# Accumulator clear and the "added" counters in the expert and overflow loops

A Trainium2 kernel in raw Bass, reviewed for correctness before it was run.

## The reference

~~~python
import math
import jax, jax.numpy as jnp
from jax import lax
import numpy as np
D_MODEL = 1024
BATCH = 1
SEQ = 256
DEPTH = 1
DEC_BATCH = 8
DEC_SEQ = 4
PAST_LEN = 2048
PAGE_SIZE = 128
GLA_HEADS = 4
GLA_DK = D_MODEL // 8
GLA_DV = D_MODEL // 4
GLA_QK = GLA_HEADS * GLA_DK
GLA_VW = GLA_HEADS * GLA_DV
GLA_GATE_RANK = 16
GLA_TAU = 16.0
GLA_CHUNK = 64
GDN_HEADS = 8
GDN_DK = D_MODEL // 8
GDN_DV = D_MODEL // 8
GDN_QK = GDN_HEADS * GDN_DK
GDN_VW = GDN_HEADS * GDN_DV
GDN_CONV = 4
GDN_CONV_DIM = 2 * GDN_QK + GDN_VW
GDN_CHUNK = 64
IN_SPLITS = (GLA_QK, GLA_QK, GLA_VW, GLA_VW, GLA_GATE_RANK,
             GDN_CONV_DIM, GDN_VW, GDN_HEADS, GDN_HEADS, D_MODEL, D_MODEL)
D_IN = 2 * GLA_QK + 2 * GLA_VW + GLA_GATE_RANK + GDN_CONV_DIM + GDN_VW + 2 * GDN_HEADS + 2 * D_MODEL
N_GROUPS = 4
EXPERTS_PER_GROUP = 4
D_EXPERT = D_MODEL // 2
TOP_K = 2
N_MOD = 6
NORM_EPS = 1e-6
L2_EPS = 1e-6
kernel_name = 'hybrid_gla_gdn_hmoe_adaln_step'
def _rms_norm(x, w):
    xf = x.astype(jnp.float32)
    y = xf * lax.rsqrt(jnp.mean(xf * xf, axis=-1, keepdims=True) + NORM_EPS)
    return (y * w.astype(jnp.float32)).astype(x.dtype)
def _l2norm(x):
    return x * lax.rsqrt(jnp.sum(x * x, axis=-1, keepdims=True) + L2_EPS)
def _split(x, sizes):
    out, off = [], 0
    for s in sizes:
        out.append(x[..., off:off + s])
        off += s
    return out
def _to_chunks(x, C):
    B, T, H = x.shape[:3]
    x = x.reshape((B, T // C, C, H) + x.shape[3:])
    return x.transpose((1, 0, 3, 2) + tuple(range(4, x.ndim)))
def _from_chunks(o):
    N, B, H, C, d = o.shape
    return o.transpose(1, 0, 3, 2, 4).reshape(B, N * C, H, d)
def _gla_chunked(q, k, v, log_a, S0):
    C = math.gcd(q.shape[1], GLA_CHUNK)
    causal = jnp.tril(jnp.ones((C, C), dtype=bool))
    def step(S, inp):
        qc, kc, vc, gc = inp
        b = jnp.cumsum(gc, axis=2)
        diff = b[:, :, :, None, :] - b[:, :, None, :, :]
        dec = jnp.exp(jnp.where(causal[:, :, None], diff, -jnp.inf))
        A = jnp.einsum('bhtd,bhsd,bhtsd->bhts', qc, kc, dec)
        o = (jnp.einsum('bhtd,bhdv->bhtv', qc * jnp.exp(b), S)
             + jnp.einsum('bhts,bhsv->bhtv', A, vc))
        b_last = b[:, :, -1:, :]
        S = (jnp.exp(b_last[:, :, 0, :, None]) * S
             + jnp.einsum('bhsd,bhsv->bhdv', kc * jnp.exp(b_last - b), vc))
        return S, o
    S, o = lax.scan(step, S0, (_to_chunks(q, C), _to_chunks(k, C), _to_chunks(v, C), _to_chunks(log_a, C)))
    return _from_chunks(o), S
def _gdn_chunked(q, k, v, log_g, beta, S0):
    C = math.gcd(q.shape[1], GDN_CHUNK)
    dv = v.shape[-1]
    incl = jnp.tril(jnp.ones((C, C), dtype=bool))
    strict = jnp.tril(jnp.ones((C, C), dtype=bool), k=-1)
    def step(S, inp):
        qc, kc, vc, gc, bc = inp
        b = jnp.cumsum(gc, axis=-1)
        diff = b[..., :, None] - b[..., None, :]
        dec = jnp.exp(jnp.where(incl, diff, -jnp.inf))
        kb = kc * bc[..., None]
        L = jnp.where(strict, jnp.einsum('bhtd,bhsd->bhts', kb, kc) * dec, 0.0)
        rhs = jnp.concatenate([vc * bc[..., None], kb * jnp.exp(b)[..., None]], axis=-1)
        X = lax.linalg.triangular_solve(L, rhs, left_side=True, lower=True, unit_diagonal=True)
        u, w = X[..., :dv], X[..., dv:]
        v_new = u - jnp.einsum('bhtd,bhdv->bhtv', w, S)
        attn = jnp.einsum('bhtd,bhsd->bhts', qc, kc) * dec
        o = (jnp.einsum('bhtd,bhdv->bhtv', qc * jnp.exp(b)[..., None], S)
             + jnp.einsum('bhts,bhsv->bhtv', attn, v_new))
        b_last = b[..., -1:]
        S = (jnp.exp(b_last)[..., None] * S
             + jnp.einsum('bhsd,bhsv->bhdv', kc * jnp.exp(b_last - b)[..., None], v_new))
        return S, o
    S, o = lax.scan(step, S0, (_to_chunks(q, C), _to_chunks(k, C), _to_chunks(v, C),
                               _to_chunks(log_g, C), _to_chunks(beta, C)))
    return _from_chunks(o), S
def _causal_conv(x, buf, w):
    T = x.shape[1]
    xp = jnp.concatenate([buf.astype(x.dtype), x], axis=1)
    y = xp[:, 0:T] * w[0]
    for j in range(1, GDN_CONV):
        y = y + xp[:, j:j + T] * w[j]
    return jax.nn.silu(y), xp[:, -(GDN_CONV - 1):]
def _mixer(h, S_gla, S_gdn, conv_buf, w_in, w_gla_a2, b_gla_a, gla_norm_w, w_conv,
           gdn_A_log, gdn_dt_bias, gdn_norm_w, w_out):
    f32 = jnp.float32
    B, T, _ = h.shape
    proj = h @ w_in
    qa, ka, va, ga, ra, qkv_b, zb, beta_raw, a_raw, gate_a, gate_b = _split(proj, IN_SPLITS)
    q = qa.reshape(B, T, GLA_HEADS, GLA_DK).astype(f32) * GLA_DK ** -0.5
    k = ka.reshape(B, T, GLA_HEADS, GLA_DK).astype(f32)
    v = va.reshape(B, T, GLA_HEADS, GLA_DV).astype(f32)
    log_a = jax.nn.log_sigmoid((ra @ w_gla_a2 + b_gla_a).astype(f32)) / GLA_TAU
    log_a = log_a.reshape(B, T, GLA_HEADS, GLA_DK)
    o, S_gla = _gla_chunked(q, k, v, log_a, S_gla.astype(f32))
    o_a = _rms_norm(o, gla_norm_w).reshape(B, T, GLA_VW) * jax.nn.silu(ga.astype(f32))
    qkv, conv_buf = _causal_conv(qkv_b, conv_buf, w_conv)
    qb, kb, vb = _split(qkv, (GDN_QK, GDN_QK, GDN_VW))
    q = _l2norm(qb.reshape(B, T, GDN_HEADS, GDN_DK).astype(f32)) * GDN_DK ** -0.5
    k = _l2norm(kb.reshape(B, T, GDN_HEADS, GDN_DK).astype(f32))
    v = vb.reshape(B, T, GDN_HEADS, GDN_DV).astype(f32)
    beta = jax.nn.sigmoid(beta_raw.astype(f32))
    log_g = -jnp.exp(gdn_A_log.astype(f32)) * jax.nn.softplus(a_raw.astype(f32) + gdn_dt_bias.astype(f32))
    o, S_gdn = _gdn_chunked(q, k, v, log_g, beta, S_gdn.astype(f32))
    o_b = _rms_norm(o, gdn_norm_w).reshape(B, T, GDN_VW) * jax.nn.silu(zb.astype(f32))
    merged = jax.nn.sigmoid(gate_a.astype(f32)) * o_a + jax.nn.sigmoid(gate_b.astype(f32)) * o_b
    return merged.astype(h.dtype) @ w_out, S_gla, S_gdn, conv_buf
def _moe(h, w_gr, b_gr, w_er, b_er, w_g, w_u, w_d):
    f32 = jnp.float32
    B, T, D = h.shape
    M = B * T
    hf = h.reshape(M, D)
    gp = jax.nn.softmax((hf @ w_gr).astype(f32) + b_gr.astype(f32), axis=-1)
    g_w, g_idx = lax.top_k(gp, 1)
    el = ((hf @ w_er).astype(f32) + b_er.astype(f32)).reshape(M, N_GROUPS, EXPERTS_PER_GROUP)
    el = jnp.take_along_axis(el, g_idx[:, :, None], axis=1)[:, 0]
    e_w, e_idx = lax.top_k(jax.nn.softmax(el, axis=-1), TOP_K)
    e_w = e_w / jnp.sum(e_w, axis=-1, keepdims=True)
    within = jnp.einsum('mk,mke->me', e_w, jax.nn.one_hot(e_idx, EXPERTS_PER_GROUP, dtype=f32))
    comb = ((jax.nn.one_hot(g_idx[:, 0], N_GROUPS, dtype=f32) * g_w)[:, :, None]
            * within[:, None, :]).astype(h.dtype)
    out = jnp.zeros_like(hf)
    for g in range(N_GROUPS):
        a = jnp.einsum('md,edf->mef', hf, w_g[g])
        u = jnp.einsum('md,edf->mef', hf, w_u[g])
        hid = jax.nn.silu(a) * u * comb[:, g, :, None]
        out = out + jnp.einsum('mef,efd->md', hid, w_d[g])
    return out.reshape(B, T, D)
def _trunk(x, c, st_gla, st_gdn, st_conv, params):
    (w_ada, b_ada, norm1_w, w_in, w_gla_a2, b_gla_a, gla_norm_w, w_conv, gdn_A_log, gdn_dt_bias,
     gdn_norm_w, w_out, norm2_w, w_group_router, b_group_router, w_expert_router, b_expert_router,
     w_exp_gate, w_exp_up, w_exp_down, final_norm_w) = params
    new_gla, new_gdn, new_conv = [], [], []
    cs = jax.nn.silu(c)
    for l in range(DEPTH):
        mod = (cs @ w_ada[l] + b_ada[l]).reshape(c.shape[0], N_MOD, D_MODEL)[:, :, None, :]
        shift1, scale1, gate1, shift2, scale2, gate2 = [mod[:, i] for i in range(N_MOD)]
        h = _rms_norm(x, norm1_w[l]) * (1 + scale1) + shift1
        y, sg, sd, cb = _mixer(h, st_gla[l], st_gdn[l], st_conv[l], w_in[l], w_gla_a2[l], b_gla_a[l],
                               gla_norm_w[l], w_conv[l], gdn_A_log[l], gdn_dt_bias[l], gdn_norm_w[l], w_out[l])
        x = x + gate1 * y
        h = _rms_norm(x, norm2_w[l]) * (1 + scale2) + shift2
        x = x + gate2 * _moe(h, w_group_router[l], b_group_router[l], w_expert_router[l],
                             b_expert_router[l], w_exp_gate[l], w_exp_up[l], w_exp_down[l])
        new_gla.append(sg)
        new_gdn.append(sd)
        new_conv.append(cb)
    return _rms_norm(x, final_norm_w), jnp.stack(new_gla), jnp.stack(new_gdn), jnp.stack(new_conv)
def setup_inputs(seed: int = 0) -> dict:
    key = jax.random.key(seed)
    ks = jax.random.split(key, 32)
    f32 = jnp.float32
    def nrm(k, shape, scale):
        return jax.random.normal(k, shape, f32) * scale
    L, D, G, E, F = DEPTH, D_MODEL, N_GROUPS, EXPERTS_PER_GROUP, D_EXPERT
    dt = jnp.exp(jax.random.uniform(ks[10], (L, GDN_HEADS), f32) * (math.log(0.1) - math.log(0.001)) + math.log(0.001))
    return {
        'x_prompt': nrm(ks[0], (BATCH, SEQ, D), 1.0),
        'x_sample': nrm(ks[1], (DEC_BATCH, DEC_SEQ, D), 1.0),
        'c_prompt': nrm(ks[2], (BATCH, D), 1.0),
        'c_sample': nrm(ks[3], (DEC_BATCH, D), 1.0),
        'state_gla': nrm(ks[4], (L, DEC_BATCH, GLA_HEADS, GLA_DK, GLA_DV), 0.5),
        'state_gdn': nrm(ks[5], (L, DEC_BATCH, GDN_HEADS, GDN_DK, GDN_DV), 0.1),
        'state_conv': nrm(ks[6], (L, DEC_BATCH, GDN_CONV - 1, GDN_CONV_DIM), 1.0),
        'w_ada': nrm(ks[7], (L, D, N_MOD * D), 0.5 * D ** -0.5),
        'b_ada': nrm(ks[8], (L, N_MOD * D), 0.02),
        'norm1_w': 1.0 + nrm(ks[9], (L, D), 0.02),
        'w_in': nrm(ks[11], (L, D, D_IN), D ** -0.5),
        'w_gla_a2': nrm(ks[12], (L, GLA_GATE_RANK, GLA_QK), GLA_GATE_RANK ** -0.5),
        'b_gla_a': nrm(ks[13], (L, GLA_QK), 0.1),
        'gla_norm_w': 1.0 + nrm(ks[14], (L, GLA_DV), 0.02),
        'w_conv': nrm(ks[15], (L, GDN_CONV, GDN_CONV_DIM), GDN_CONV ** -0.5),
        'gdn_A_log': jnp.log(jax.random.uniform(ks[16], (L, GDN_HEADS), f32, 1.0, 16.0)),
        'gdn_dt_bias': dt + jnp.log(-jnp.expm1(-dt)),
        'gdn_norm_w': 1.0 + nrm(ks[17], (L, GDN_DV), 0.02),
        'w_out': nrm(ks[18], (L, D, D), D ** -0.5),
        'norm2_w': 1.0 + nrm(ks[19], (L, D), 0.02),
        'w_group_router': nrm(ks[20], (L, D, G), D ** -0.5),
        'b_group_router': nrm(ks[21], (L, G), 0.01),
        'w_expert_router': nrm(ks[22], (L, D, G * E), D ** -0.5),
        'b_expert_router': nrm(ks[23], (L, G * E), 0.01),
        'w_exp_gate': nrm(ks[24], (L, G, E, D, F), D ** -0.5),
        'w_exp_up': nrm(ks[25], (L, G, E, D, F), D ** -0.5),
        'w_exp_down': nrm(ks[26], (L, G, E, F, D), F ** -0.5),
        'final_norm_w': 1.0 + nrm(ks[27], (D,), 0.02),
    }
def reference(x_prompt, x_sample, c_prompt, c_sample, state_gla, state_gdn, state_conv,
              w_ada, b_ada, norm1_w, w_in, w_gla_a2, b_gla_a, gla_norm_w, w_conv, gdn_A_log,
              gdn_dt_bias, gdn_norm_w, w_out, norm2_w, w_group_router, b_group_router,
              w_expert_router, b_expert_router, w_exp_gate, w_exp_up, w_exp_down, final_norm_w):
    params = (w_ada, b_ada, norm1_w, w_in, w_gla_a2, b_gla_a, gla_norm_w, w_conv, gdn_A_log,
              gdn_dt_bias, gdn_norm_w, w_out, norm2_w, w_group_router, b_group_router,
              w_expert_router, b_expert_router, w_exp_gate, w_exp_up, w_exp_down, final_norm_w)
    Bp = x_prompt.shape[0]
    zero_gla = jnp.zeros((DEPTH, Bp, GLA_HEADS, GLA_DK, GLA_DV), jnp.float32)
    zero_gdn = jnp.zeros((DEPTH, Bp, GDN_HEADS, GDN_DK, GDN_DV), jnp.float32)
    zero_conv = jnp.zeros((DEPTH, Bp, GDN_CONV - 1, GDN_CONV_DIM), x_prompt.dtype)
    y_prompt, gla_p, gdn_p, conv_p = _trunk(x_prompt, c_prompt, zero_gla, zero_gdn, zero_conv, params)
    y_sample, gla_s, gdn_s, conv_s = _trunk(x_sample, c_sample, state_gla, state_gdn, state_conv, params)
    return (y_prompt, y_sample,
            gla_p.astype(state_gla.dtype), gdn_p.astype(state_gdn.dtype), conv_p.astype(state_conv.dtype),
            gla_s.astype(state_gla.dtype), gdn_s.astype(state_gdn.dtype), conv_s.astype(state_conv.dtype))
_drawn_inputs = setup_inputs
def setup_inputs(seed=0):
    import zlib
    import numpy as np
    out = dict(_drawn_inputs(seed))
    spreads = {}
    factors = {'gla_norm_w': 8.0,
     'gdn_norm_w': 5.889,
     'norm2_w': 5.565,
     'b_group_router': 8.0,
     'b_expert_router': 41.023,
     'final_norm_w': 9.549}
    for name, (base, spread) in spreads.items():
        noise = np.random.default_rng([zlib.crc32(name.encode()), seed]).standard_normal(out[name].shape)
        drawn = base * np.exp(spread * noise) if base else spread * noise
        out[name] = __import__('jax').numpy.asarray(drawn.astype(out[name].dtype))
    for name, factor in factors.items():
        out[name] = (out[name] * factor).astype(out[name].dtype)
    return out
~~~

## The kernel before

This version passed the check below.

Parts that the change does not touch are left out, as marked.

~~~python
from contextlib import ExitStack
import numpy as np
import concourse.bass as bass
import concourse.mybir as mybir
F32 = mybir.dt.float32
ALU = mybir.AluOpType
ACT = mybir.ActivationFunctionType
AX = mybir.AxisListType.X
P = 128
D = 1024
KD = D // P
SEQ, NSEQ, DT = 256, 8, 4
TOK = SEQ + NSEQ * DT
NC9 = 1 + NSEQ
TILES = ((0, 128), (128, 128), (256, 32))
HA, DKA, DVA = 4, 128, 256
HB, DKB, DVB = 8, 128, 128
RANK = 16
TAU = 16.0
TAPS = 4
NG, EPG = 4, 4
NE = NG * EPG
DE = 512
EPS = 1e-6
CONV0 = 3088
CT = 24
XPW = 3 + SEQ + NSEQ * (3 + DT)
YW = XPW - 3
SAMP0 = 3 + SEQ
LEVELS = 7
PROJ = ([("qa", i, 128 * i) for i in range(4)] + [("ka", i, 512 + 128 * i) for i in range(4)]
# ... lines 32 to 37 left out
NPROJ = len(PROJ)
NPROJ_CV = 32
SLOTS = 64
PAIR = 2 * SLOTS
MORE = -(-(TOK - SLOTS) // PAIR)
OVER = 2 * TOK // (SLOTS + 1)
CW = 256
RING = 5
VEC = {"b_ada": (0, 48), "norm1": (48, 8), "norm2": (56, 8), "final": (64, 8), "gla_norm": (72, 2),
       "gdn_norm": (74, 1)}
NVEC = 75
def constants():
# ... lines 50 to 63 left out
    parts["iota"] = np.tile(np.arange(float(P))[None, :], (P, 1))
    r, e = np.arange(MORE * NE) // NE, np.arange(MORE * NE) % NE
    parts["over_at"] = pad((SLOTS + PAIR * r * 1.0)[:, None])
    parts["over_expert"] = pad(np.tile((1.0 * e)[:, None], (1, P)))
    parts["over_base"] = pad(np.tile((SLOTS + PAIR * r * 1.0)[:, None], (1, P)))
# ... lines 69 to 73 left out
CONST, CONST_AT = constants()
class Signals:
# ... lines 76 to 79 left out
    def sem(self, kind):
        if kind not in self.sems:
            self.sems[kind] = self.ctx.enter_context(self.nc.semaphore(kind))
# ... lines 83 to 115 left out
def _program(nc, ctx, I, O, known):
    S = Signals(nc, ctx, known)
    done, need = S.done, S.need
    mark, when = S.mark, S.when
    ARENA = 53200
    arena = ctx.enter_context(nc.sbuf_tensor("arena", [P, ARENA], F32))
# ... lines 122 to 150 left out
    TRI = (tri, tri, const("tri_s"))
    LAST = (ones, ones, const("same_s"))
    W = carve(RING, KD, CW)
    GA = carve(KD, TOK)
    QKA = carve(KD, TOK)
    GB_at = top[0]
    GB = carve(KD, TOK)
# ... lines 158 to 186 left out
    SA = carve(HA, DVA)
    SB = carve(HB, DVB)
# ... lines 189 to 194 left out
    E = carve(HB, P)
    AT = carve(HB, P)
    LT = carve(HB, P)
    Lm = carve(HB, P)
    Y = carve(HB, P)
    X_at = top[0]
    X = carve(HB, 2, P)
    R = carve(HB, P)
# ... lines 203 to 223 left out
    EW = carve(3, 2, 4096, at=mixer_only)
    yrow = carve(3, D, at=mixer_only)
    top[0] = persistent
    h2t = carve(3, D)
    acc = carve(KD, TOK)
    Dg, Dc = carve(3, 2, SLOTS), carve(3, 2, SLOTS)
    DT_ = carve(TOK)
# ... lines 231 to 240 left out
    el16 = carve(3, 16)
    sel = carve(3, NE)
    comb, rank = carve(3, NE + 2), carve(3, NE + 2)
    sel4 = carve(3, MORE * NE)
    over = carve(40)
    oneh = carve(OVER)
    expB, rankO, combO = carve(OVER), carve(3, OVER), carve(3, OVER)
    rankJ, combJ = carve(3), carve(3)
    hitE = carve(NE)
    tabf = carve(2 * OVER + 2)
    tab = carve(2 * OVER + 2).bitcast(mybir.dt.int32)
    assert top[0] <= mixer_only
    pm = [ctx.enter_context(nc.psum_tensor(f"bank{i}", [P, 512], F32)) for i in range(8)]
    T, V, A, G = nc.tensor, nc.vector, nc.scalar, nc.gpsimd
# ... lines 255 to 268 left out
    GLA_AT = {23: 0, 29: 1, 37: 2}
    GDN_AT = {47: 0, 57: 1, 67: 2}
# ... lines 271 to 279 left out
    schedule += [("ada", c) for c in range(8, 24)]
    schedule += [("merge",), ("wout",), ("norm", 2), ("router",), ("experts",), ("final",)]
    for item in schedule:
        kind, c = item[0], item[-1]
# ... lines 284 to 307 left out
    PE = [None]
# ... lines 309 to 334 left out
    def named(prefix, names):
        return {n: ctx.enter_context(nc.semaphore(f"{prefix}_{n}")) for n in names}
    STEPS = ("dispatch", "scatter_matrix", "scatter_matrix_read", "gathered", "gather_read0", "gather_read1", "gate",
             "up", "softplus_step", "softplus", "log_sigmoid", "sigmoid", "silu", "hidden", "turned", "turned_read",
             "down", "down_read0", "down_read1", "scattered", "added", "picked")
    main_sems, over_sems = named("expert", STEPS), named("overflow", STEPS)
    expert_loaded = [ctx.enter_context(nc.semaphore(f"expert_loaded{i}")) for i in range(3)]
    over_loaded = [ctx.enter_context(nc.semaphore(f"overflow_loaded{i}")) for i in range(3)]
# ... lines 343 to 353 left out
    def _(pe):
# ... lines 355 to 521 left out
        def gdn(m):
            o, n = TILES[m]
            t = f"gdn{m} "
            HG = 4
# ... lines 526 to 643 left out
                        for j in range(HG):
                            h = HG * g + j
                            last = mm(b[:, 128 * j:128 * j + 128], kem2[0:32, s % 2, 128 * h:128 * h + 128],
                                      R[0:32, h, :])
                        done(last, "gdn_products", f"gdn state product {s} {g}")
            for g in range(2):
                need(pe, t + "oN")
                b = take(4 + g, t + f"oT{g}")
                for j in range(4):
                    c = 4 * g + j
                    last = tr(b[:, 128 * j:128 * j + n], oNb[0:n, 128 * c:128 * c + 128], n)
                done(last, "gdn_products", t + f"oT{g} ready")
        def wout():
            for c in range(4):
                need(pe, loaded(("wout", c)))
                w = slot(("wout", c))
                for j in range(2):
                    d = 2 * c + j
                    if d == 0:
                        need(pe, *[f"merged {k}" for k in range(KD)])
                    b = ring_bank(f"wout{d}")
                    for k in range(KD):
                        last = mm(b[:, 0:TOK], w[:, k, 128 * j:128 * j + 128], GA[:, k, :], k == 0, k == KD - 1)
                    done(last, "projected", f"wout{d} ready", *([used(("wout", c))] if j == 1 else []))
        def router():
            need(pe, "router weights", *[f"h2 {d}" for d in range(KD)])
            b = ring_bank("router")
            for m, (o, n) in enumerate(TILES):
                for k in range(KD):
                    last = mm(b[0:n, 20 * m:20 * m + 20], hT[:, k, o:o + n], rtw[:, k, :], k == 0, k == KD - 1)
            done(last, "router_products", "router ready")
            for m, (o, n) in enumerate(TILES):
                for g in range(2):
                    b = ring_bank(f"h2t{m}{g}")
                    for c in range(4):
                        last = tr(b[0:n, 128 * c:128 * c + 128], hT[:, 4 * g + c, o:o + n], 128)
                    done(last, "transposed", f"h2t{m}{g} ready")
            need(pe, "sel4")
            b = ring_bank("rank")
            for m, (o, n) in enumerate(TILES):
                for q in range(m):
                    mm(b[0:n, NE * m:NE * m + NE], ones[:, 0:n], sel[:, q, :], q == 0, False)
                mm(b[0:n, NE * m:NE * m + NE], tri[0:n, 0:n], sel[0:n, m, :], m == 0, True)
            for m, (o, n) in enumerate(TILES):
                last = mm(b[0:MORE * NE, 64:65], sel4[0:n, m, :], ones[0:n, 0:1], m == 0, m == 2)
            done(last, "router_products", "rank ready")
            need(pe, "over flags")
            q = MORE * NE
            b = ring_bank("over")
            mm(b[0:q, 0:1], tri[0:q, 0:q], over[0:q, 0:1])
            done(mm(b[0:1, 8:9], over[0:q, 0:1], ones[0:q, 0:1]), "router_products", "over ready")
            need(pe, "one-hot")
            b = ring_bank("table")
            mm(b[:, 0:OVER], const("over_expert")[0:q, :], oneh[0:q, :])
            done(mm(b[:, 16:16 + OVER], const("over_base")[0:q, :], oneh[0:q, :]), "router_products", "table ready")
        def expert_block(i, n, loaded_sem, second):
            def products(out, lhs, kind, k, half, K):
                for x in range(2):
                    wt = EW[:, kind, x * second, :].rearrange("p (k n) -> p k n", k=K)
                    last = mm(out[SLOTS * x:SLOTS * x + SLOTS, :], lhs[:, k, SLOTS * x:SLOTS * x + SLOTS],
                              wt[:, k, 512 * half:512 * half + 512], k == 0, k == K - 1)
                return last
            pe.wait_ge(n["dispatch"], i + 1)
            for g in range(2):
                for k in range(4):
                    for m, (o, w) in enumerate(TILES):
                        last = mm(pm[g][:, PAIR * k:PAIR * k + PAIR],
                                  h2t[0:w, m, 512 * g + 128 * k:512 * g + 128 * k + 128],
                                  Dg[0:w, m].rearrange("p a b -> p (a b)"), m == 0, m == 2)
                last.then_inc(n["gathered"], 1)
            pe.wait_ge(loaded_sem[0], 16 * (i + 1))
            pe.wait_ge(n["gather_read0"], i + 1)
            for k in range(KD):
                if k == 4:
                    pe.wait_ge(n["gather_read1"], i + 1)
                last = products(pm[2], hg, 0, k, 0, KD)
            last.then_inc(n["gate"], 1)
            pe.wait_ge(n["added"], KD * i)
            for m, (o, w) in enumerate(TILES):
                last = tr(pm[4][0:PAIR, o:o + w], Dc[0:w, m].rearrange("p a b -> p (a b)"), w)
            last.then_inc(n["scatter_matrix"], 1)
            pe.wait_ge(loaded_sem[1], 16 * (i + 1))
            for k in range(KD):
                last = products(pm[3], hg, 1, k, 0, KD)
            last.then_inc(n["up"], 1)
            pe.wait_ge(n["hidden"], i + 1)
            for f in range(4):
                last = tr(pm[5][:, PAIR * f:PAIR * f + PAIR], hid[0:PAIR, 128 * f:128 * f + 128], PAIR)
            last.then_inc(n["turned"], 1)
            pe.wait_ge(loaded_sem[2], 16 * (i + 1))
            pe.wait_ge(n["turned_read"], i + 1)
            for g in range(2):
                for k in range(4):
                    last = products(pm[6 + g], hidT, 2, k, g, 4)
                last.then_inc(n["down"], 1)
            pe.wait_ge(n["down_read0"], i + 1)
            for d in range(KD):
                if d == 3:
                    pe.wait_ge(n["down_read1"], i + 1)
                if d >= 4:
                    pe.wait_ge(n["added"], KD * i + d - 3)
                last = mm(pm[4 + d % 4][:, 0:TOK], yt[0:PAIR, 128 * d:128 * d + 128], DT_[0:PAIR, :])
                last.then_inc(n["scattered"], 1)
        def experts():
            need(pe, "router done")
            with pe.Fori(0, NE // 2) as i:
                expert_block(i, main_sems, expert_loaded, 1)
            pe.wait_ge(main_sems["added"], KD * (NE // 2))
            overflow(pe, lambda j: expert_block(j, over_sems, over_loaded, 0))
        def final():
            b = ring_bank("norm3")
            for d in range(KD):
                need(pe, f"square3 {d}")
                last = mm(b[:, 0:TOK], ones, hT[:, d, :], d == 0, d == KD - 1)
            done(last, "norm_sums", "norm3 ready")
            for g in range(2):
                for m, (o, n) in enumerate(TILES):
                    need(pe, *[f"yf {4 * g + j}" for j in range(4)])
                    b = ring_bank(f"y{g}{m}")
                    for j in range(4):
                        last = tr(b[0:n, 128 * j:128 * j + 128], hT[:, 4 * g + j, o:o + n], 128)
                    done(last, "transposed", f"y{g}{m} ready")
        run(locals())
    @block.vector
    def _(dve):
        def head():
            need(dve, "c exp1", "c rows")
            done(V.scalar_tensor_tensor(csx[0:NC9, 1, :], crow[0:NC9, :], 0.0, csx[0:NC9, 0, :], ALU.min, ALU.subtract),
                 "head_by_vector", "c ls")
            need(dve, "c sig")
            done(V.tensor_tensor(crow[0:NC9, :], crow[0:NC9, :], csx[0:NC9, 1, :], ALU.mult), "head_by_vector",
                 "silu(c)")
            need(dve, "vec ready")
            V.tensor_copy(vecT[:, 0:NVEC], rb("vec")[:, 0:NVEC])
            done(V.tensor_copy(convT[:, 0:96], rb("vec")[:, 128:224]), "head_by_vector", "read vec")
            for d in range(KD):
                need(dve, f"x{d} ready")
                done(V.tensor_copy(xT[:, d, :], rb(f"x{d}")[:, 0:TOK]), "head_by_vector", f"read x{d}")
            for g in range(2):
                need(dve, f"cb{g} ready")
                done(V.tensor_copy(cbT[:, 12 * g:12 * g + 12, :],
                                   rb(f"cb{g}")[:, 0:288].rearrange("p (a b) -> p a b", b=24)),
                     "head_by_vector", f"read cb{g}")
            need(dve, "c ready")
            done(V.tensor_copy(csT, rb("c")[:, 0:KD * NC9].rearrange("p (a b) -> p a b", b=NC9)),
                 "head_by_vector", "read c")
        def ada(c):
            need(dve, f"ada{c} ready", "read vec")
            done(V.tensor_tensor(modT[:, 2 * c:2 * c + 2, :],
                                 rb(f"ada{c}")[:, 0:2 * NC9].rearrange("p (a b) -> p a b", b=NC9),
                                 bc(vecT[:, 2 * c:2 * c + 2], NC9), ALU.add),
                 "ada_by_vector", f"read ada{c}")
        def norm(i):
            base = 24 * (i - 1)
            need(dve, f"read ada{(base + 15) // 2}")
            AA = A1 if i == 1 else A2
            o, _ = VEC[f"norm{i}"]
            done(V.scalar_tensor_tensor(AA, modT[:, base + 8:base + 16, :], 1.0, bc(vecT[:, o:o + 8], NC9),
                                        ALU.add, ALU.mult), "norm_by_vector", f"A{i}")
            need(dve, f"rstd{i}", f"A{i}", f"norm{i} ready")
            for d in range(KD):
                done(V.tensor_tensor(hT[:, d, :], xT[:, d, :], rsB, ALU.mult), "norm_by_vector", f"n{i} {d}")
            for d in range(KD):
                need(dve, f"n{i} {d}")
                V.tensor_scalar(hT[:, d, 0:SEQ], hT[:, d, 0:SEQ], AA[:, d, 0:1], modT[:, base + d, 0:1], ALU.mult,
                                ALU.add)
                hs = hT[:, d, SEQ:TOK].rearrange("p (s t) -> p s t", t=DT)
                done(V.tensor_tensor(hs, hs, bc(AA[:, d, 1:NC9], DT), ALU.mult), "norm_by_vector", f"m{i} {d}")
            for d in range(KD):
                need(dve, f"m{i} {d}")
                hs = hT[:, d, SEQ:TOK].rearrange("p (s t) -> p s t", t=DT)
                done(V.tensor_tensor(hs, hs, bc(modT[:, base + d, 1:NC9], DT), ALU.add), "norm_by_vector",
                     f"h{i} {d}")
        def small():
            need(dve, "ra ready", "raT ones")
            done(V.tensor_copy(raT[0:RANK, :], rb("ra")[0:RANK, 0:TOK]), "small_by_vector", "read ra", "raT")
            need(dve, "ba ready", "ba zero", "adt")
            V.tensor_copy(ba[:, 0:2, :], rb("ba")[:, 0:32].rearrange("p (a b) -> p a b", b=16))
            done(V.tensor_copy(ba[0:32, 2, :], rb("ba")[0:32, 32:48]), "small_by_vector", "read ba")
            need(dve, "read ba")
            done(V.tensor_tensor(ba[:, :, 8:16], ba[:, :, 8:16], mid(adt[:, 1, :], 3), ALU.add), "small_by_vector",
                 "a + dt")
            need(dve, "small ln")
            V.scalar_tensor_tensor(beta, ba[:, :, 0:8], 0.0, bcum_tmp(0), ALU.min, ALU.subtract)
            done(V.scalar_tensor_tensor(gt, ba[:, :, 8:16], 0.0, bcum_tmp(1), ALU.max, ALU.add), "small_by_vector",
# ... lines 829 to 835 left out
            need(dve, "bcum ready")
            need(dve, "bcum zero")
            for m, (o, n) in enumerate(TILES):
                V.tensor_copy(bcum[0:n, m, :], rb("bcum")[0:n, 8 * m:8 * m + 8])
# ... lines 840 to 845 left out
        def step(s):
# ... lines 847 to 861 left out
            if 0 <= s4 < NPROJ:
# ... lines 863 to 886 left out
                if kind in ("gsa", "gsb"):
                    GG = GA if kind == "gsa" else GB
# ... lines 889 to 989 left out
        def gdn(m):
            o, n = TILES[m]
            t = f"gdn{m} "
            HG = 4
# ... lines 994 to 1149 left out
        def residual(d, src, gate, read, new, kind):
# ... lines 1151 to 1156 left out
            done(V.tensor_tensor(xT[:, d, SEQ:TOK], xT[:, d, SEQ:TOK], gs[:, d % 2, :], ALU.add), kind, new)
        def router():
            need(dve, "router ready", "router bias", "rt zero")
            V.tensor_copy(rt[:, 0:2, :], rb("router")[:, 0:40].rearrange("p (a b) -> p a b", b=20))
            done(V.tensor_copy(rt[0:32, 2, :], rb("router")[0:32, 40:60]), "router_by_vector", "read router")
            k = [0]
            def st(ins, *ev):
                k[0] += 1
                done(ins, "router_by_vector", f"rstep{k[0]}", *ev)
                need(dve, f"rstep{k[0]}")
            need(dve, "read router")
            st(V.tensor_tensor(rt, rt, mid(rtb, 3), ALU.add))
            r = rs_
# ... lines 1170 to 1192 left out
            st(V.scalar_tensor_tensor(r["p2"], r["h1"], -4.0, r["p1"], ALU.mult, ALU.add))
            first_max(r["p2"], "w2", "hh", 2)
            st(V.tensor_scalar(one("w1"), one("w2"), 1.0, None, ALU.add))
            st(V.reciprocal(one("w1"), one("w1")))
            st(V.tensor_tensor(r["within"], r["hh"], spread("w2"), ALU.mult))
            st(V.tensor_tensor(r["within"], r["within"], r["h1"], ALU.add))
            st(V.tensor_tensor(one("w1"), one("w1"), one("gw"), ALU.mult))
            st(V.tensor_tensor(r["within"], r["within"], spread("w1"), ALU.mult))
            c4 = comb[:, :, 0:NE].rearrange("p m (g e) -> p m g e", e=4)
            for m in range(3):
                st(V.tensor_tensor(c4[:, m], bc(r["gsel"][:, m, :], 4), mid(r["within"][:, m, :], 4), ALU.mult),
                   *(["comb"] if m == 2 else []))
            for m in range(3):
                st(V.tensor_tensor(r["tmp"][:, m, :], r["hh"][:, m, :], r["h1"][:, m, :], ALU.add))
                st(V.tensor_tensor(sel.rearrange("p m (g e) -> p m g e", e=4)[:, m], bc(r["gsel"][:, m, :], 4),
                                   mid(r["tmp"][:, m, :], 4), ALU.mult))
            st(V.tensor_copy(sel4.rearrange("p m (r e) -> p m r e", e=NE),
                             sel.unsqueeze(2).to_broadcast([P, 3, MORE, NE])), "sel4")
            for m, (o, n) in enumerate(TILES):
                for g in range(2):
                    need(dve, f"h2t{m}{g} ready")
                    done(V.tensor_copy(h2t[0:n, m, 512 * g:512 * g + 512], rb(f"h2t{m}{g}")[0:n, :]),
                         "router_by_vector", f"read h2t{m}{g}")
            q = MORE * NE
            need(dve, "rank ready")
            b = rb("rank")
            for m, (o, n) in enumerate(TILES):
                st(V.tensor_tensor(rank[0:n, m, 0:NE], b[0:n, NE * m:NE * m + NE], sel[0:n, m, :], ALU.mult))
                st(V.tensor_scalar(rank[0:n, m, 0:NE], rank[0:n, m, 0:NE], -1.0, None, ALU.add))
            st(V.tensor_tensor(over[0:q, 0:1], b[0:q, 64:65], const("over_at")[0:q, :], ALU.is_gt), "read rank",
               "over flags")
            need(dve, "over ready")
            b = rb("over")
            st(V.tensor_scalar(over[0:q, 1:2], b[0:q, 0:1], -1.0, None, ALU.add))
            st(V.tensor_copy(tab[0:1, 0:1], b[0:1, 8:9]), "read over")
            st(V.tensor_scalar(oneh[0:q, :], const("iota")[0:q, 0:OVER], over[0:q, 1:2], over[0:q, 0:1],
                               ALU.is_equal, ALU.mult), "one-hot")
            need(dve, "table ready")
            b = rb("table")
            st(V.tensor_copy(tab[0:1, 1:1 + OVER], b[0:1, 0:OVER]), "tables")
            st(V.tensor_copy(expB, b[:, 0:OVER]))
            st(V.tensor_copy(rankO, mid(b[:, 16:16 + OVER], 3)), "read table")
            st(V.tensor_copy(over_scratch, rankO), "router done")
        over_scratch = combO
        def dispatch(places, n):
            for s0, ns, iota, rank_of, comb_of in places:
                for m, (o, w) in enumerate(TILES):
                    dg, dc = [t[0:w, m].rearrange("p a b -> p (a b)")[:, s0:s0 + ns] for t in (Dg, Dc)]
                    V.tensor_scalar(dg, iota[0:w], rank_of(m, w), None, ALU.is_equal)
                    last = V.tensor_scalar(dc, iota[0:w], rank_of(m, w), comb_of(m, w), ALU.is_equal, ALU.mult)
            last.then_inc(n["dispatch"], 1)
        def dispatch_pair(first):
            def place(x):
                def column(table):
                    return lambda m, w: table[0:w, m, bass.ds(first + x, 1)]
                return SLOTS * x, SLOTS, const("iota")[:, 0:SLOTS], column(rank), column(comb)
            dispatch([place(0), place(1)], main_sems)
        def expert_block(i, n, next_dispatch):
            dve.wait_ge(n["gathered"], 2 * i + 1)
            V.tensor_copy(hg[:, 0:4, :], pm[0][:, 0:4 * PAIR].rearrange("p (k s) -> p k s", s=PAIR)) \
                .then_inc(n["gather_read0"], 1)
            s = sg2[0:PAIR]
            dve.wait_ge(n["softplus"], i + 1)
            V.scalar_tensor_tensor(s, pm[2][0:PAIR, :], 0.0, s, ALU.min, ALU.subtract).then_inc(n["log_sigmoid"], 1)
            dve.wait_ge(n["scatter_matrix"], i + 1)
            V.tensor_copy(DT_[0:PAIR, :], pm[4][0:PAIR, 0:TOK]).then_inc(n["scatter_matrix_read"], 1)
            dve.wait_ge(n["sigmoid"], i + 1)
            V.tensor_tensor(s, pm[2][0:PAIR, :], s, ALU.mult).then_inc(n["silu"], 1)
            next_dispatch()
            dve.wait_ge(n["silu"], i + 1)
            dve.wait_ge(n["up"], i + 1)
            V.tensor_tensor(hid[0:PAIR], pm[3][0:PAIR, :], s, ALU.mult).then_inc(n["hidden"], 1)
            dve.wait_ge(n["turned"], i + 1)
            V.tensor_copy(hidT, pm[5][:, 0:4 * PAIR].rearrange("p (k s) -> p k s", s=PAIR)) \
                .then_inc(n["turned_read"], 1)
            dve.wait_ge(n["down"], 2 * i + 1)
            V.tensor_copy(yt[0:PAIR, 0:512], pm[6][0:PAIR, :]).then_inc(n["down_read0"], 1)
            dve.wait_ge(n["added"], KD * i)
            for d in range(KD):
                dve.wait_ge(n["scattered"], KD * i + d + 1)
                V.tensor_tensor(acc[:, d, :], acc[:, d, :], pm[4 + d % 4][:, 0:TOK], ALU.add).then_inc(n["added"], 1)
        def experts():
            done(V.memset(acc, 0.0), "router_by_vector", "acc zero")
            need(dve, "acc zero", "router done")
            dispatch_pair(0)
            with dve.Fori(0, NE // 2) as i:
                expert_block(i, main_sems, lambda: dispatch_pair(2 * i + 2))
            dve.wait_ge(main_sems["added"], KD * (NE // 2))
            dve.wait_ge(main_sems["dispatch"], NE // 2 + 1)
            def one_over(j):
                V.tensor_tensor(hitE, const("iota")[:, 0:NE], expB[:, bass.ds(j, 1)].to_broadcast([P, NE]),
                                ALU.is_equal).then_inc(over_sems["picked"], 1)
                dve.wait_ge(over_sems["picked"], 6 * j + 1)
                V.tensor_tensor(el16, rank[:, :, 0:NE], mid(hitE, 3), ALU.mult).then_inc(over_sems["picked"], 1)
                dve.wait_ge(over_sems["picked"], 6 * j + 2)
                V.tensor_reduce(rankJ, el16, AX, ALU.add).then_inc(over_sems["picked"], 1)
                dve.wait_ge(over_sems["picked"], 6 * j + 3)
                V.tensor_tensor(rankJ, rankJ, rankO[:, :, bass.ds(j, 1)].rearrange("p m a -> p (m a)"),
                                ALU.subtract).then_inc(over_sems["picked"], 1)
                V.tensor_tensor(el16, comb[:, :, 0:NE], mid(hitE, 3), ALU.mult).then_inc(over_sems["picked"], 1)
                dve.wait_ge(over_sems["picked"], 6 * j + 5)
                V.tensor_reduce(combJ, el16, AX, ALU.add).then_inc(over_sems["picked"], 1)
                dve.wait_ge(over_sems["picked"], 6 * j + 6)
                dispatch([(0, PAIR, const("iota")[:, 0:PAIR], lambda m, w: rankJ[0:w, m:m + 1],
                           lambda m, w: combJ[0:w, m:m + 1])], over_sems)
                expert_block(j, over_sems, lambda: None)
                dve.wait_ge(over_sems["added"], KD * (j + 1))
            overflow(dve, one_over)
        def final():
            need(dve, "read ada23")
            for d in range(KD):
                residual(d, acc[:, d, :], 40, f"moe {d}", f"x3 {d}", "final_by_vector")
            fo = VEC["final"][0]
            need(dve, "rstd3", "norm3 ready")
            for d in range(KD):
                done(V.scalar_tensor_tensor(hT[:, d, :], xT[:, d, :], vecT[:, fo + d:fo + d + 1], rsB, ALU.mult,
                                            ALU.mult), "final_by_vector", f"yf {d}")
            for g in range(2):
                for m, (o, n) in enumerate(TILES):
                    need(dve, f"y{g}{m} ready")
                    done(V.tensor_copy(yrow[0:n, m, 512 * g:512 * g + 512], rb(f"y{g}{m}")[0:n, :]),
                         "final_by_vector", f"read y{g}{m}")
        run(locals())
    @block.scalar
    def _(act):
        A.preload_act_table_set("natural_log_exp_and_others")
        one = ones[:, 0:1]
        def lnexp(dst, src, n=P, kind="", event=None):
            done(A.activation(dst, src, ACT.Abs), kind, event + " abs")
            need(act, event + " abs")
            done(A.activation(dst, dst, ACT.Exp, scale=-1.0), kind, event + " exp")
            need(act, event + " exp")
            done(A.activation(dst, dst, ACT.Ln, bias=one[0:n]), kind, event)
        def rstd(dst, src, scale, kind, event, n=P, bias=None, mid_event=None):
            ev = [mid_event] if mid_event else []
            done(A.activation(dst, src, ACT.Ln, bias=const("eps")[0:n], scale=scale), kind, event + " ln", *ev)
            need(act, event + " ln")
            if bias is None:
                ins = A.activation(dst, dst, ACT.Exp, scale=-0.5)
            else:
                ins = A.activation(dst, dst, ACT.Exp, scale=-0.5, bias=bias)
            done(ins, kind, event)
        def head():
            need(act, "consts", "c rows")
            lnexp(csx[0:NC9, 0, :], crow[0:NC9, :], NC9, "head_by_scalar", "c exp1")
            need(act, "c ls")
            done(A.activation(csx[0:NC9, 1, :], csx[0:NC9, 1, :], ACT.Exp), "head_by_scalar", "c sig")
            for d in range(KD):
                need(act, f"read x{d}")
                done(A.activation(hT[:, d, :], xT[:, d, :], ACT.Square), "head_by_scalar", f"square1 {d}")
        def norm(i):
            if i == 2:
                for d in range(KD):
                    need(act, f"x2 {d}", f"proj{NPROJ - 1} ready")
                    done(A.activation(hT[:, d, :], xT[:, d, :], ACT.Square), "norm_by_scalar", f"square2 {d}")
            need(act, f"norm{i} ready")
            if i == 2:
                need(act, "h1 7")
            rstd(rsB, rb(f"norm{i}")[:, 0:TOK], 1.0 / D, "norm_by_scalar", f"rstd{i}", mid_event=f"read norm{i}")
        def small():
            need(act, "a + dt")
            t0 = sgm[:, 0, 0:24].rearrange("p (a b) -> p a b", b=8)
            t1 = sgm[:, 0, 24:48].rearrange("p (a b) -> p a b", b=8)
            A.activation(t0, ba[:, :, 0:8], ACT.Abs)
            done(A.activation(t1, ba[:, :, 8:16], ACT.Abs), "small_by_scalar", "small abs")
            need(act, "small abs")
            tt = sgm[:, 0, 0:48]
            done(A.activation(tt, tt, ACT.Exp, scale=-1.0), "small_by_scalar", "small exp")
            need(act, "small exp")
            done(A.activation(tt, tt, ACT.Ln, bias=one), "small_by_scalar", "small ln")
            done(A.activation(adt[:, 0, :], adt[:, 0, :], ACT.Exp), "small_by_scalar", "exp A")
            need(act, "softplus")
            done(A.activation(beta, beta, ACT.Exp), "small_by_scalar", "beta")
            need(act, "b rest")
            done(A.activation(eSs, rb("bcum")[:, 64:128].rearrange("p (s h) -> p s h", h=HB), ACT.Exp),
                 "small_by_scalar", "read bcum")
            A.activation(ebB, bcum, ACT.Exp)
            A.activation(eSd, blast, ACT.Exp)
            done(A.activation(elB, gt, ACT.Exp), "small_by_scalar", "exp b")
        def step(s):
            s5, s4, s3, s2, s0 = s - 5, s - 4, s - 3, s - 2, s
            if 0 <= s5 < NPROJ:
                kind, i, _ = PROJ[s5]
                if kind == "cv" and i < 16:
# ... lines 1377 to 1403 left out
            if s0 < NPROJ:
# ... lines 1405 to 1412 left out
                elif kind == "cv":
                    x = xp[:, s0 % 2]
                    need(act, "xp zero", "read cb1")
                    if i >= 2:
                        need(act, f"tap3 {s0 - 2}", f"cc{i - 2}")
# ... lines 1418 to 1463 left out
        def gdn(m):
            o, n = TILES[m]
            t = f"gdn{m} "
            HG = 4
# ... lines 1468 to 1481 left out
            rstd(srs[0:n, :], ssum[0:n, :], 1.0 / DVB, "gdn_by_scalar", t + "rstd", n=n)
        def router():
            need(act, "gd")
            done(A.activation(rs_["dd"], rs_["dd"], ACT.Exp), "router_by_scalar", "gexp")
# ... lines 1486 to 1502 left out
        def experts():
            need(act, "router done")
            with act.Fori(0, NE // 2) as i:
                expert_block(i, main_sems)
            overflow(act, lambda j: expert_block(j, over_sems))
        def final():
            for d in range(KD):
# ... lines 1510 to 1515 left out
    def _(pool):
        def head():
            need(pool, "x rows")
            done(G.memset(ba, 0.0), "cleared", "ba zero")
            G.memset(bcum, 0.0)
            done(G.memset(blast, 0.0), "cleared", "bcum zero")
            done(G.memset(xp, 0.0), "cleared", "xp zero")
            done(G.memset(raT[0:32, :], 1.0), "cleared", "raT ones")
        def step(s):
# ... lines 1525 to 1541 left out
        def gdn(m):
            if m == 2:
                for s in range(NSEQ):
# ... lines 1545 to 1547 left out
                    done(G.tensor_scalar(kem2[0:32, s % 2, :], ke[0:32].rearrange("p a b -> p (a b)"),
                                         const("seq")[0:32, s:s + 1], None, ALU.mult), "masked_keys", f"kem2 {s}")
        def router():
            need(pool, "merged 7", "wout7 ready")
            G.memset(rank, 0.0)
            G.memset(comb, 0.0)
            done(G.memset(rt, 0.0), "cleared", "rt zero")
        run(locals())
    @block.sync
    def _(sp):
# ... lines 1558 to 1585 left out
        done(sp.dma_start(rtw[:, :, 4:20], I["w_expert_router"].rearrange("(k p) n -> p k n", p=P)), "loaded_router",
             "router weights", by=16)
        done(sp.dma_start(rtb[:, 0:4], I["b_group_router"].rearrange("(a n) -> a n", a=1).to_broadcast([P, 4])),
             "loaded_rtb", by=16)
        done(sp.dma_start(rtb[:, 4:20], I["b_expert_router"].rearrange("(a n) -> a n", a=1).to_broadcast([P, 16])),
             "loaded_rtb", "router bias", by=16)
        outs = []
        for n, (name, src) in enumerate(chunks):
# ... lines 1594 to 1628 left out
        for kind in range(3):
            load_expert(kind, slice(0, 2), 2, expert_loaded)
        with sp.Fori(1, NE // 2) as i:
            pair = bass.ds(2 * i, 2)
            sp.wait_ge(main_sems["gate"], i)
            load_expert(0, pair, 2, expert_loaded)
            sp.wait_ge(main_sems["up"], i)
            load_expert(1, pair, 2, expert_loaded)
            sp.wait_ge(main_sems["down"], 2 * i)
            load_expert(2, pair, 2, expert_loaded)
        def over_load(j):
            sp.wait_ge(over_sems["dispatch"], j + 1)
            e = bass.ds(sp.value_load(tab[0:1, bass.ds(j + 1, 1)], min_val=0, max_val=NE - 1), 1)
            for kind in range(3):
                load_expert(kind, e, 1, over_loaded)
        need(sp, "router done")
        sp.wait_ge(main_sems["down"], NE)
        overflow(sp, over_load)
        for g in range(2):
# ... lines 1648 to 1653 left out
_SHAPES = {
# ... lines 1655 to 1657 left out
_NAMES = ("w_ada", "b_ada", "norm1_w", "w_in", "w_gla_a2", "b_gla_a", "gla_norm_w", "w_conv", "gdn_A_log",
# ... lines 1659 to 1671 left out
def build(arrays, known=None):
    import concourse.bacc as bacc
    nc = bacc.Bacc("TRN2", target_bir_lowering=False, num_devices=1)
    ins = {k: nc.dram_tensor("in_" + k, v.shape, F32, kind="ExternalInput").ap() for k, v in arrays.items()}
    outs = {k: nc.dram_tensor("out_" + k, s, F32, kind="ExternalOutput").ap() for k, s in _SHAPES.items()}
    marks = program(nc, ins, outs, known)
    return nc, marks
def kernel(**inputs):
# ... lines 1680 to 1683 left out
    for _ in range(2):
        nc = bacc.Bacc("TRN2", target_bir_lowering=False, num_devices=1)
        ins = {k: nc.dram_tensor("in_" + k, v.shape, F32, kind="ExternalInput").ap() for k, v in arrays.items()}
        outs = {k: nc.dram_tensor("out_" + k, s, F32, kind="ExternalOutput").ap() for k, s in _SHAPES.items()}
# ... lines 1688 to 1695 left out
~~~

## The change

The zeroing of the expert accumulator `acc` stops being a separately named event and becomes the first count on `main_sems["added"]`. The wait that already guards each block's additions then also covers the clear, and the vector engine can start the first dispatch without waiting for the memset. Both loops share one `expert_block`, so the overflow counter is seeded too, by a small memset of `combJ`. Every threshold on "added" moves up by one to match.

~~~diff
--- before.py
+++ after.py
@@ -717,9 +717,9 @@
                 if k == 4:
                     pe.wait_ge(n["gather_read1"], i + 1)
                 last = products(pm[2], hg, 0, k, 0, KD)
             last.then_inc(n["gate"], 1)
-            pe.wait_ge(n["added"], KD * i)
+            pe.wait_ge(n["added"], KD * i + 1)
             for m, (o, w) in enumerate(TILES):
                 last = tr(pm[4][0:PAIR, o:o + w], Dc[0:w, m].rearrange("p a b -> p (a b)"), w)
             last.then_inc(n["scatter_matrix"], 1)
             pe.wait_ge(loaded_sem[1], 16 * (i + 1))
@@ -740,16 +740,16 @@
             for d in range(KD):
                 if d == 3:
                     pe.wait_ge(n["down_read1"], i + 1)
                 if d >= 4:
-                    pe.wait_ge(n["added"], KD * i + d - 3)
+                    pe.wait_ge(n["added"], KD * i + d - 2)
                 last = mm(pm[4 + d % 4][:, 0:TOK], yt[0:PAIR, 128 * d:128 * d + 128], DT_[0:PAIR, :])
                 last.then_inc(n["scattered"], 1)
         def experts():
             need(pe, "router done")
             with pe.Fori(0, NE // 2) as i:
                 expert_block(i, main_sems, expert_loaded, 1)
-            pe.wait_ge(main_sems["added"], KD * (NE // 2))
+            pe.wait_ge(main_sems["added"], KD * (NE // 2) + 1)
             overflow(pe, lambda j: expert_block(j, over_sems, over_loaded, 0))
         def final():
             b = ring_bank("norm3")
             for d in range(KD):
@@ -1266,19 +1266,20 @@
             V.tensor_copy(hidT, pm[5][:, 0:4 * PAIR].rearrange("p (k s) -> p k s", s=PAIR)) \
                 .then_inc(n["turned_read"], 1)
             dve.wait_ge(n["down"], 2 * i + 1)
             V.tensor_copy(yt[0:PAIR, 0:512], pm[6][0:PAIR, :]).then_inc(n["down_read0"], 1)
-            dve.wait_ge(n["added"], KD * i)
+            dve.wait_ge(n["added"], KD * i + 1)
             for d in range(KD):
                 dve.wait_ge(n["scattered"], KD * i + d + 1)
                 V.tensor_tensor(acc[:, d, :], acc[:, d, :], pm[4 + d % 4][:, 0:TOK], ALU.add).then_inc(n["added"], 1)
         def experts():
-            done(V.memset(acc, 0.0), "router_by_vector", "acc zero")
-            need(dve, "acc zero", "router done")
+            V.memset(acc, 0.0).then_inc(main_sems["added"], 1)
+            V.memset(combJ, 0.0).then_inc(over_sems["added"], 1)
+            need(dve, "router done")
             dispatch_pair(0)
             with dve.Fori(0, NE // 2) as i:
                 expert_block(i, main_sems, lambda: dispatch_pair(2 * i + 2))
-            dve.wait_ge(main_sems["added"], KD * (NE // 2))
+            dve.wait_ge(main_sems["added"], KD * (NE // 2) + 1)
             dve.wait_ge(main_sems["dispatch"], NE // 2 + 1)
             def one_over(j):
                 V.tensor_tensor(hitE, const("iota")[:, 0:NE], expB[:, bass.ds(j, 1)].to_broadcast([P, NE]),
                                 ALU.is_equal).then_inc(over_sems["picked"], 1)
@@ -1295,9 +1296,9 @@
                 dve.wait_ge(over_sems["picked"], 6 * j + 6)
                 dispatch([(0, PAIR, const("iota")[:, 0:PAIR], lambda m, w: rankJ[0:w, m:m + 1],
                            lambda m, w: combJ[0:w, m:m + 1])], over_sems)
                 expert_block(j, over_sems, lambda: None)
-                dve.wait_ge(over_sems["added"], KD * (j + 1))
+                dve.wait_ge(over_sems["added"], KD * (j + 1) + 1)
             overflow(dve, one_over)
         def final():
             need(dve, "read ada23")
             for d in range(KD):
~~~

## The check

The check is the build for the chip, then a run in the instruction-level simulator with its race detector on. The run must end, and the outputs must be finite and agree with the reference within bounds. The ways it can end:

A. it passes
B. a data race: two accesses to the same memory (SBUF, PSUM or DRAM) that nothing orders, a PSUM bank conflict among them
C. a semaphore race: a wait that different increments can meet, or an increment or clear that is not ordered with a wait and can change what the wait sees
D. deadlock or hang: instructions wait on each other for ever, whether the build finds the cycle, the simulator stops, or the run times out
E. NaN or inf turns up in an output or on the way
F. wrong values: finite, but they differ from the reference by more than the check allows
G. a read of memory that was never written or still holds another tile's data, or an access out of bounds
H. the build refuses the kernel: no space, an operand or instruction that the hardware rules do not allow, or a check of the builder such as low-precision accumulation
I. the chip stops the program with an error

## The review, before the run

**Main counter.** `V.memset(acc, 0.0).then_inc(main_sems["added"], 1)` brings the counter to 1. Each trip then adds `KD` = 8, so trip i begins when the counter can reach 8i+1, and after eight trips it stands at 65.
- PE before the transpose into `pm[4]` waits for `KD * i + 1`. That means every addition of trip i-1 has finished with banks 4 to 7. At i=0 it waits only for the memset.
- PE at d=4..7 waits for 8i+2..8i+5, which is the seed plus additions 0..3 of this trip. Bank `pm[4 + d % 4]` is therefore read before it is written again. A threshold left at `d - 3` would have been one short.
- DVE before its additions waits for `KD * i + 1`. At i=0 this orders the memset before the first read of `acc`. In later trips it orders the previous trip's writes.
- The waits after the loop on PE and DVE are both `KD * (NE // 2) + 1` = 65, exactly the total.

**Overflow counter.** `V.memset(combJ, 0.0).then_inc(over_sems["added"], 1)` gives 1. Trip j ends at 8(j+1)+1, which is what `one_over` waits for. PE and DVE inside the shared block wait for 8j+1, and 1 is already there at j=0. With no overflow trips the seed stays unused, which harms nothing.

**Deadlock.** Both memsets are issued before the first dispatch and depend on nothing that PE does in the loop. PE's new wait for 1 at i=0 is met before it has any gathered block to work on. No threshold exceeds the increments available when it is reached.

**Semaphore order.** Each "added" counter is incremented by DVE alone, and DVE finishes in order. No other engine's increment can satisfy a wait in place of the intended one. The old code already relied on this for the eight unseparated additions.

**The removed wait on "acc zero".** `dispatch_pair(0)` now runs without waiting for the memset. It reads `rank`, `comb` and the constant iota, and writes `Dg` and `Dc`. None of these is `acc`. `need(dve, "router done")` still orders the router's writes.

**`combJ` written earlier.** It used to be written first by `V.tensor_reduce(combJ, ...)` in an overflow trip.
- Its later writer follows DVE waits on "dispatch" and "picked", which are incremented by DVE instructions behind the memset. The write-after-write is ordered, and no other engine reads `combJ` in the visible code.
- It lies in the region that starts at `persistent` and is reused from the mixer. Its neighbour `combO` is already written on all 128 partitions during the router by `V.tensor_copy(over_scratch, rankO)`. `rank` and `comb` are cleared after "merged 7" and "wout7 ready". DVE itself has passed the residual and norm 2, which follow `wout`, so the old contents have been read.

**`acc` memset.** It stands at the same point of DVE's stream as before, so its ordering against the older contents of that memory is unchanged.

**Other buffers.** `yt`, `hg`, `hidT`, `DT_`, `Dg`, `Dc` and `EW` keep their waits on "gathered", "down", "turned", "scatter_matrix" and "dispatch". The sync engine's visible waits use "gate", "up", "down", "dispatch" and "router done", none of which is shifted.

**Numerics and build.** The arithmetic is identical, and the zero written to `combJ` is overwritten before use. The register expressions have the same form as `KD * i + d - 3`, which already built.

**Least trusted place.** The scalar engine's `expert_block` and the `overflow` helper are not shown. An unshifted wait on "added" there would be one count weak. The scalar block does not appear to need one: PE's in-order "gathered", "gate" and "down" already imply that the earlier reads of `hg` and `yt` are finished. A hidden `need` of "acc zero" is also unlikely, because only DVE touches `acc` in the visible code.

Chances: A 92%, B 3%, C 2%, D 1%, E 0.3%, F 0.7%, G 0.3%, H 0.5%, I 0.2%.

Forecast: A

## The result

The version passed the check.

## Which parts matter

Each of these was run through the same check:

- the change without its part at lines 751 to 751 (from `pe.wait_ge(main_sems["added"], KD * (NE // 2))`) of the kernel before: passed the check
- the change without its part at lines 1275 to 1276 (from `done(V.memset(acc, 0.0), "router_by_vector", "acc zero")`) of the kernel before: deadlocked ("DeadlockException: Deadlock detected! / simulate(): machine quiescent with 45 timeline(s) still parked — deadlock: /   core 0 I-2713: parked on DeviceAcquire { device: Engine { engine: PE, component: WAIT_STAGE }, role: OTHER, parts: DeviceParts { mask: 65535, mode: 0 } }")
- the change without its part at lines 1280 to 1299 (from `dve.wait_ge(main_sems["added"], KD * (NE // 2))`) of the kernel before: passed the check

## Why

**The seed is what the new numbers stand on.** `V.memset(acc, 0.0).then_inc(main_sems["added"], 1)` makes the counter 1. Each trip adds `KD` = 8, so trip i starts at 8i+1 and the loop ends at 65.

The run without lines 1275 to 1276 kept the shifted waits but lost both seeds, and it deadlocked. In trip 0, PE's `pe.wait_ge(n["added"], KD * i + 1)` stands before `last.then_inc(n["scatter_matrix"], 1)`. On DVE, `dve.wait_ge(n["scatter_matrix"], i + 1)` stands before the loop that holds `then_inc(n["added"], 1)`. PE then waits for a first count that only DVE can give, and DVE waits for PE's transposes. The message names PE's `WAIT_STAGE`; that the wait is this one comes from the code.

With the seed there is no cycle. The memset precedes `dispatch_pair(0)` on DVE, and PE cannot pass `pe.wait_ge(n["dispatch"], i + 1)` before that dispatch.

**Reuse of banks 4 to 7.** DVE reads `pm[4 + d % 4]` for each addition, and PE writes the same bank again four steps later. The wait `KD * i + d - 2` gives 8i+2 at d=4: the seed, 8i earlier additions and this trip's addition 0, the one that reads `pm[4]`. Left at `d - 3`, it would be 8i+1, which is already met when PE begins its scatter products. PE could then write `pm[4]` while DVE reads it, a bank conflict. That slip is not run.

**Two parts that the check did not need one at a time.** The run that left PE's wait after the loop at 64 passed. At 64 only the last addition, which reads `pm[7]`, can be open.
- PE's next block waits on `over_sems["dispatch"]`, which DVE increments only after its own wait for 65.
- With no overflow trip, PE's `final` needs `square3`, which is expected to depend on DVE's `x3` results; those scalar lines are left out.

The run that left DVE's waits after the loop and in `one_over` one short also passed. The open access is then the addition to `acc[:, 7, :]`.
- In an overflow trip, DVE waits on its own later instructions through "picked" before it adds to `acc` again.
- In `final`, seven other residuals come before the one that reads d = 7, though the residual's waits are left out.

The full thresholds state the intended order, but each of these two parts alone was not needed on this input. Both one short together is not run.

**Trip thresholds left at `KD * i`.** By the code, PE's transposes into `pm[4]` would still follow addition 4 of the previous trip, since 8i counts mean 8i-1 additions. DVE's additions in trip 0 would still follow the memset through its wait on its own "silu". Neither is run alone.

**`combJ`.** Its memset only carries the overflow seed; `V.tensor_reduce(combJ, ...)` rewrites it before use. Without that seed alone, the same cycle would arise at j=0 if the overflow loop has a trip. The deadlocked run removed both seeds and stops in the main loop by the code, so it does not test the overflow seed.

**Not settled.** Nothing shown tells how many overflow trips this input takes. The scalar engine's `expert_block` and the `overflow` helper are left out.

## On a chip

The pass covers one set of inputs and the simulator's timing; a routing with a different number of overflow trips is left open, as the code takes that number from data. Within a trip's scatter products, banks 4 to 7 pass between PE and DVE by "added" and "scattered", and the Trainium skill's page "PSUM — Partial Sum Buffer" says the chip does not arbitrate a bank conflict but raises an error. No chip run is shown.

## The review in hindsight

The forecast was right. The deciding step was to count the seed into each threshold: "Each trip then adds `KD` = 8, so trip i begins when the counter can reach 8i+1, and after eight trips it stands at 65." The deadlock step was closed properly too: the memsets stand before the first dispatch, and PE needs that dispatch before it reaches the new wait. The run without the seeds shows that this was a place where the change could hang.

The step on `KD * i + d - 2` also named a shift that the bank reuse needs, saying that `d - 3` would have been one short.

One thing was left unsaid. The review lists the waits after the loops as equal to the total, but does not ask what a count one short would expose there. Two runs show that each of those parts could be left out alone. Following the last addition forward, to `pm[7]` and `acc[:, 7, :]`, would have shown from the code that later waits cover most of it. This does not weaken the forecast.

## What to carry to other kernels

When an extra first count is put on a semaphore, list every wait on it and recompute each threshold with the seed included, on every engine and in every loop that shares the code. Check that the seed is issued before anything that depends on the first wait: shifted waits without the seed deadlocked here. A wait left one count short leaves an access open: find it and look for another wait that covers it. Two of the runs here passed with such a wait, which does not by itself show that it is safe on a chip.
